# A change to a kernel

A Trainium2 kernel in raw Bass. Each change is traced through the code before it is run; then its result is given, and at the end why.

## The inputs

From the reference program:

~~~python
D_MODEL = 1024
BATCH = 1
SEQ = 256
DEPTH = 1
GRID_W = 64
CTX_LEN = 256
CHUNK = 128
RET_HEADS = 4
RET_DK = 128
RET_DV = 128
ML_HEADS = 4
ML_DH = 128
RET_W = RET_HEADS * RET_DK
RET_VW = RET_HEADS * RET_DV
ML_W = ML_HEADS * ML_DH
N_ML_GATES = 4 * ML_HEADS
FFN_HIDDEN = -((-8 * D_MODEL) // (3 * 256)) * 256
ROPE_BASE = 10000.0
EPS = 1e-6
IN_WIDTHS = (RET_W, RET_W, RET_VW, RET_VW, ML_W, ML_W, ML_W, ML_W, N_ML_GATES, D_MODEL, D_MODEL)
IN_COLS = sum(IN_WIDTHS)
DEPTH_2 = 2
NORM_EPS = 1e-6
NEG_INF = -1e30
A_HEADS = 8
A_KV_HEADS = 2
A_HEAD_DIM = 64
WINDOW = 128
A_BLOCK = 128
B_WIDTH = 512
B_GROUPS = 4
B_CHUNK = 128
C_HEADS = 8
C_Q_LORA = 384
C_KV_LORA = 256
C_NOPE = 64
C_ROPE = 32
C_V = 64
C_BLOCK = 128
D_WIDTH = 512
D_CONV = 3
N_EXPERTS = 16
EXPERT_FF = 1024
EC_FACTOR = 2
A_Q_W = A_HEADS * A_HEAD_DIM
A_KV_W = A_KV_HEADS * A_HEAD_DIM
EVEN_CTX_COLS = 2 * A_KV_W
EVEN_IN = EVEN_CTX_COLS + A_Q_W + 2 * B_WIDTH
EVEN_OUT = A_Q_W + B_WIDTH
def setup_inputs(seed=0):
    out = dict(first_inputs(seed))
    for name, value in second_inputs(seed + 1).items():
        if name != "x":
            out[name + "_2"] = value
    return out
def setup_inputs(seed=0):
    import zlib
    import numpy as np
    out = dict(_drawn_inputs(seed))
    spreads = {}
    factors = {'norm1_gain': 4.389,
     'norm2_gain': 7.098,
     'mod_b_2': 3.621,
     'norm2_g_2': 3.657,
     'ev_sink_2': 8.0,
     'ev_sgu_norm_g_2': 5.561,
     'ev_sgu_b_2': 2.891,
     'od_q_norm_g_2': 8.0,
     'od_w_uq_2': 2.916,
     'od_kv_norm_g_2': 8.0}
    for name, (base, spread) in spreads.items():
        noise = np.random.default_rng([zlib.crc32(name.encode()), seed]).standard_normal(out[name].shape)
        drawn = base * np.exp(spread * noise) if base else spread * noise
        out[name] = jnp.asarray(drawn.astype(out[name].dtype))
    for name, factor in factors.items():
        out[name] = (out[name] * factor).astype(out[name].dtype)
    return out
~~~

## The kernel

This version passes the check below. Parts that the changes do not touch are left out, as marked.

~~~python
from contextlib import ExitStack
import concourse.bass as bass
import numpy as np
from concourse import mybir
F32 = mybir.dt.float32
ACT = mybir.ActivationFunctionType
ALU = mybir.AluOpType
AX = mybir.AxisListType.X
P = 128
D = 1024
KD = D // P
N = 256
TC = N // P
# ... lines 14 to 21 left out
AH = 8
# ... lines 23 to 25 left out
C_ID, C_LE, C_GE, C_ONE, C_SWAP, C_SEL, C_IOTA, C_PICK, C_END = 0, 128, 256, 384, 512, 640, 644, 676, 680
R_TS, R_ST, R_T1, R_TR, R_COS, R_SIN, R_SF, R_SB, R_END = 0, 256, 512, 768, 1024, 1280, 1536, 1538, 1540
M_COS, M_SIN, M_SWAP, M_HI, M_LO, M_END = 0, 256, 512, 640, 768, 896
# ... lines 29 to 31 left out
V_EVB, V_KV, V_QN, V_CONV = 240, 244, 246, 249
V_LG, V_SINK, V_GB, V_END = 261, 269, 277, 278
def rope_table(per_head, heads):
# ... lines 35 to 42 left out
    return (np.tile(np.concatenate([cos, cos]), (heads, 1)),
            np.tile(np.concatenate([-sin, sin]), (heads, 1)))
# ... lines 45 to 89 left out
def weight_blocks(w):
    out = []
    def w8(name, a, c0, width):
        out.append((name, width, k_major(a, c0, width)))
# ... lines 94 to 110 left out
    for b in range(KF // 2):
        both = np.concatenate([w_f[:, FFN * s + 256 * b:FFN * s + 256 * b + 256] for s in range(2)], axis=1)
        w8(f"fi{b}", both, 0, 512)
        w8(f"b{b}", m_w[0], 512 * b, 512)
    w8("b11", m_w[0], 512 * 11, 512)
    for b in range(KD):
        w8(f"fo{b}", w["w_ffn_out"][0], P * b, P)
# ... lines 118 to 127 stand in the diff
    w8("ocq", od, 288, 384)
    w8("ogb", od, 672, 512)
    w8("ukv", w["od_w_ukv_2"][0], 0, D)
    w8("uq", w["od_w_uq_2"][0], 0, 768)
    w8("ogc", od, 1184, 512)
    w8("ohh", od, 1696, 512)
    for b in range(2):
        w8(f"oo{b}", w["od_w_out_2"][0], 512 * b, 512)
# ... lines 136 to 141 left out
    return np.stack(parts, axis=2).reshape(DEPTH2, E, 6, P, 4 * FF)
def vector_columns(w):
    out = np.zeros((P, V_END), np.float32)
    for at, name in ((V_BADA, "b_ada"), (V_BM, "mod_b_2"), (V_N1, "norm1_gain"), (V_N2, "norm2_gain"),
                     (V_FG, "final_gain"), (V_C, "c"), (V_CC, "c_ctx"), (V_M1, "norm1_g_2"), (V_M2, "norm2_g_2"),
                     (V_FG2, "final_g_2"), (V_C2, "c_2"), (V_CC2, "c_ctx_2"), (V_EVB, "ev_sgu_b_2"),
                     (V_KV, "od_kv_norm_g_2"), (V_QN, "od_q_norm_g_2"), (V_CONV, "od_conv_w_2")):
# ... lines 149 to 156 left out
def gate_columns(w):
# ... lines 158 to 163 left out
    return out.reshape(P, KD * 128)
def laid_out(w):
    out = {"vectors": vector_columns(w), "gates": gate_columns(w), "experts": expert_blocks(w)}
    for name in ("x", "ctx", "ctx_2"):
        out[name] = feature_major(w[name][0])
    named_blocks = weight_blocks(w)
# ... lines 170 to 175 stand in the diff
class Jobs:
    def __init__(self, banks, filled, drained):
# ... lines 178 to 180 left out
    def new(self, job, late=False):
        assert job not in self.place, job
        if late:
            b, self.next_late = self.next_late, 4 + (self.next_late - 3) % 4
        else:
            b, self.next_bank = self.next_bank, (self.next_bank + 1) % 8
        self.turns[b] += 1
        self.place[job] = (b, self.turns[b])
        return self.turns[b]
    def at(self, job):
        return self.place[job]
    def bank(self, job):
        return self.banks[:, self.at(job)[0], :]
    def is_free(self, job):
        b, turn = self.at(job)
        return self.drained[b], turn - 1
    def fills(self, job):
        return self.filled[self.at(job)[0]], 1
    def is_filled(self, job):
        b, turn = self.at(job)
        return self.filled[b], turn
    def is_drained(self, job):
        b, turn = self.at(job)
        return self.drained[b], turn
class Lane:
    def __init__(self, jobs, own, flag):
        self.jobs, self.own, self.flag = jobs, own, flag
        self.n, self.raised, self.last = 0, {}, None
    def steps(self):
        self.n += 1
        self.last = (self.own, self.n)
        return self.own, 1
    def raises(self, name):
        self.raised[name] = self.raised.get(name, 0) + 1
        self.last = (self.flag(name), self.raised[name])
        return self.flag(name), 1
    def frees(self, job):
        self.last = self.jobs.is_drained(job)
        return self.last[0], 1
def two_blocks(nc, t, widths, out):
    with ExitStack() as ctx:
        def sb(name, cols):
            return ctx.enter_context(nc.sbuf_tensor(name, [P, cols], F32))
        semaphores = {}
        def flag(name):
            if name not in semaphores:
                semaphores[name] = ctx.enter_context(nc.semaphore(name))
            return semaphores[name]
# ... lines 229 to 232 left out
        hT = ctx.enter_context(nc.sbuf_tensor("hT", [P, 2, KD, N], F32))
        const = sb("const", C_END)
        phase = sb("phase", R_END)
        vec = sb("vec", V_END)
        mod = ctx.enter_context(nc.sbuf_tensor("mod", [P, 3, 48, 2], F32))
# ... lines 238 to 240 left out
        small = sb("small", 232)
        banks = ctx.enter_context(nc.psum_tensor("banks", [P, 8, 512], F32))
        def carve(at, *shape):
            n = int(np.prod(shape))
            assert at + n <= 16384, (at, shape)
            v = arena[:, at:at + n]
            if len(shape) == 1:
                return v
            names = "abcd"[:len(shape)]
            return v.rearrange(f"p ({' '.join(names)}) -> p {' '.join(names)}",
                               **dict(zip(names[1:], shape[1:])))
        ident = const[:, C_ID:C_ID + P]
# ... lines 253 to 256 left out
        hlat, hctx = hT[:, 0], hT[:, 1]
        eps = small[:, 0:1]
# ... lines 259 to 265 stand in the diff
        neg_mc = small[:, 36:37]
        mc_rep = small[:, 40:104]
        src_ret = small[:, 104:120].rearrange("p (d s h) -> p d s h", d=2, s=2)
# ... lines 269 to 275 stand in the diff
        k_src = [[carve(1024 * (2 * m + d), TC, 512) for d in range(2)] for m in range(2)]
        vc_r = carve(4096, TC, 512)
# ... lines 278 to 297 left out
        yT = hctx
        sig_r, sig_m = carve(0, KD, N), carve(2048, KD, N)
        merged = carve(4096, KD, N)
        f_g = carve(6160, KF, N)
# ... lines 302 to 318 stand in the diff
        x_g = carve(14336, 512)
        x_gT = carve(14848, 512)
        x_sil = carve(15360, 512)
        sel_of = [hT[:].rearrange("p a b c -> p (a b c)")[:, 1024 * s:1024 * s + 1024]
# ... lines 323 to 348 left out
        blocks, at = [], 0
# ... lines 350 to 354 left out
        place, before, landed = {}, {}, {}
# ... lines 356 to 378 left out
        jobs = Jobs(banks, filled, drained)
# ... lines 380 to 385 left out
        def flat(a):
            names = "abcd"[:len(a.shape) - 1]
            return a.rearrange(f"p {' '.join(names)} -> p ({' '.join(names)})") if len(names) > 1 else a
        def columns(a, n):
            return a.unsqueeze(2).broadcast_to((a.shape[0], a.shape[1], n))
# ... lines 391 to 399 stand in the diff
        def _(eng):
            mm = nc.tensor.matmul
            def used(name, job):
                last_job[name] = job
            def turn(job, pieces):
                o = jobs.bank(job)
                for at, src in pieces:
                    k = src.shape[0]
                    m = src.shape[1]
                    ins = nc.tensor.transpose(o[0:m, at:at + k], src, ident[0:k, 0:k])
                return ins
# ... lines 411 to 476 left out
            def project(pieces, first=()):
                for j, (dst, terms) in enumerate(pieces):
                    for i, (a, b) in enumerate(terms):
                        if j == 0:
                            for name in first:
                                scaled(name, i)
                        ins = mm(dst, a, b, start=(i == 0), stop=(i == len(terms) - 1))
                return ins
            def token_major(o, s, c, w):
                return [(o[:, :], [(hT[:, s, k, P * c:P * c + P], w[:, k, :]) for k in range(KD)])]
# ... lines 487 to 735 left out
            def conv_inputs(n, a):
# ... lines 737 to 742 left out
                project([(o[:, N * j:N * j + N],
# ... lines 744 to 777 stand in the diff
            eng.wait_ge(*arrives("ekv"))
            w = slot("ekv", 256)
            if jobs.new("e_k") > 1:
                eng.wait_ge(*jobs.is_free("e_k"))
            o = jobs.bank("e_k")
            project([(o[:, :], [(w[:, k, 0:P], hT[:, :, k, :]) for k in range(KD)])],
                    first=["h3_1", "h3_0"]).then_inc(*jobs.fills("e_k"))
            if jobs.new("e_v") > 1:
                eng.wait_ge(*jobs.is_free("e_v"))
# ... lines 787 to 793 left out
            for j in range(4):
                job = f"e_q{j}"
# ... lines 796 to 798 left out
                for k in range(KD):
                    for half in range(2):
                        ins = mm(o[64 * half:64 * half + 64, :], w[:, k, 64 * (j + 4 * half):64 * (j + 4 * half) + 64],
# ... lines 802 to 809 stand in the diff
                    if jobs.new("esw0") > 1:
                        eng.wait_ge(*jobs.is_free("esw0"))
                    o = jobs.bank("esw0")
                    mm(o[:, 0:N], swapA, e_k[:, 0:N], start=True, stop=True).then_inc(*jobs.fills("esw0"))
                    for a in range(2):
                        eng.wait_ge(*jobs.is_drained(f"e_q{2 * a + 1}"))
# ... lines 816 to 818 left out
                        mm(o[:, :], swapA, e_q[:, 2 * a:2 * a + 2, 0:N], start=True, stop=True).then_inc(*jobs.fills(f"esw{a + 1}"))
                eng.wait_ge(*arrives(n))
                w = slot(n, 512)
                for c in range(4):
                    job = f"{n}{c}"
# ... lines 824 to 861 stand in the diff
                for a in range(4):
                    job = f"eo{4 * b + a}"
# ... lines 864 to 870 stand in the diff
                    sum_squares(f"r{l}", s)
                eng.wait_ge(flag("router_in"), 16)
# ... lines 873 to 937 left out
            def experts(l, G):
# ... lines 939 to 946 left out
                for e in range(E):
# ... lines 948 to 980 left out
                    for half, w in stage_in(2):
                        for k in range(4):
                            kk = 4 * half + k
                            for q in range(G):
                                ins = mm(banks[M * q:M * q + M, 3, 0:W], gT[:, kk % (W // P), kk // (W // P), :],
                                         w[:, k, W * q:W * q + W], start=(kk == 0), stop=(kk == 7),
                                         skip_group_check=True)
# ... lines 988 to 1082 left out
            eng.wait_ge(flag("kr_copied_by_pool"), 1)
            for a in range(4):
# ... lines 1085 to 1100 stand in the diff
                w = slot(f"oo{b}", 512)
                for a in range(2):
# ... lines 1103 to 1106 left out
                    project([(o[:, N * j:N * j + N],
# ... lines 1108 to 1114 left out
        def _(eng):
# ... lines 1116 to 1141 left out
            eng.dma_start(phase[:], t["const_ret"]).then_inc(flag("ret_consts_in"), 16)
            eng.dma_start(flat(mg_w), t["gates"]).then_inc(flag("gate_weights_in"), 16)
            for name in names[4:]:
                if before[name] == "m_up":
                    eng.wait_ge(*jobs.is_filled(last_job["m_up"]))
                    eng.dma_start(flat(cT[:]), t["ctx_2"]).then_inc(flag("ctx2_in"), 16)
                    eng.dma_start(phase[:, 0:M_END], t["const_even"]).then_inc(flag("even_consts_in"), 16)
# ... lines 1149 to 1154 stand in the diff
                release(name)
                load(name)
            for a in range(2):
                eng.wait_ge(flag("out_normed"), 4 * a + 4)
                eng.dma_start(out[:, 1024 * a:1024 * a + 1024],
                              flat(xT[:, 4 * a:4 * a + 4, :])).then_inc(flag("out_written"), 16)
# ... lines 1161 to 1165 left out
        def _(eng):
# ... lines 1167 to 1189 left out
            def affine(s, L, c, which, hname):
                for k in range(KD // 2):
                    ins = A(hT[:, s, k, :], hT[:, s, k, :], ACT.Identity, scale=gainA[:, s, k:k + 1],
                            bias=shift_of(L, which, c, k))
                ins.then_inc(*act.raises(hname))
            def scale_shift(tag, s, L, c, which, hname):
                for a in range(4):
                    eng.wait_ge(flag(f"{tag}_divided{s}"), a + 1)
                    A(hT[:, s, 2 * a, :], hT[:, s, 2 * a, :], ACT.Identity, scale=gainA[:, s, 2 * a:2 * a + 1],
                      bias=shift_of(L, which, c, 2 * a)).then_inc(*act.raises(hname))
# ... lines 1200 to 1280 left out
            for h in range(HEADS):
                if h >= 2:
                    eng.wait_ge(*jobs.is_filled(f"ro{h - 2}"))
                for d in range(2):
                    eng.wait_ge(*act.last)
                    A(q_ret[:, h % 2, d, :], phase[:, (R_T1, R_TR)[d]:(R_T1, R_TR)[d] + N], ACT.Exp,
                               scale=lg[:, 4 * d + h:4 * d + h + 1]).then_inc(*act.raises("ret_decay"))
# ... lines 1288 to 1290 left out
            def ml_exps(h):
                if h >= 2:
                    eng.wait_ge(*jobs.is_filled(f"mo{h - 2}1"))
                for d in range(2):
# ... lines 1295 to 1298 left out
                    A(q_ml[:, h % 2, d, :], o[:, 0:N], ACT.Exp, scale=-1.0,
                                bias=mc_rep[:, 32 * d + h:32 * d + h + 1]).then_inc(*act.frees(job))
# ... lines 1301 to 1326 left out
            for b in range(4):
                for a in range(2):
                    eng.wait_ge(*jobs.is_filled(f"bg{b}{a}"))
                    o = jobs.bank(f"bg{b}{a}")
                    dst = (sig_r, sig_m)[b // 2][:, 4 * (b % 2) + 2 * a:4 * (b % 2) + 2 * a + 2, :]
# ... lines 1332 to 1356 left out
            squares(0, xT, [[f"fo{2 * a}", f"fo{2 * a + 1}"] for a in range(4)])
# ... lines 1358 to 1388 stand in the diff
                        o = jobs.bank(f"{n}{a}")
                        A(flat(o_hh[:, 2 * a:2 * a + 2, :]), o[:, :], ACT.Copy).then_inc(*act.frees(f"{n}{a}"))
# ... lines 1391 to 1393 left out
            eng.wait_ge(*jobs.is_filled("e_k"))
            o = jobs.bank("e_k")
            A(e_k, o[:, :], ACT.Copy).then_inc(*act.frees("e_k"))
            for j in range(4):
                eng.wait_ge(*jobs.is_filled(f"e_q{j}"))
# ... lines 1399 to 1416 stand in the diff
                for s in streams:
# ... lines 1418 to 1421 left out
                A(logit[:, 0:32 * len(streams)], logit[:, 0:32 * len(streams)], ACT.Exp).then_inc(*act.raises("router_exp"))
# ... lines 1423 to 1507 left out
            for a in range(4):
                eng.wait_ge(*jobs.is_filled(f"oq{a}"))
                o = jobs.bank(f"oq{a}")
                A(flat(o_q[0:96, 2 * a:2 * a + 2, :]), o[0:96, :], ACT.Copy).then_inc(*act.frees(f"oq{a}"))
            for a in range(2):
                eng.wait_ge(*jobs.is_filled(f"ogc{a}"))
                o = jobs.bank(f"ogc{a}")
                A(flat(o_gc[:, 2 * a:2 * a + 2, :]), o[:, :], ACT.Copy).then_inc(*act.frees(f"ogc{a}"))
# ... lines 1516 to 1525 stand in the diff
            stds("out", 0)
        @block.vector
        def _(eng):
            dve = Lane(jobs, flag("dve_done"), flag)
            V = nc.vector
            TT, TS, STT = V.tensor_tensor, V.tensor_scalar, V.scalar_tensor_tensor
# ... lines 1532 to 1539 left out
            def mod_sum(l, b):
                g, at = mod_place[l, b]
# ... lines 1542 to 1556 left out
            def mods_placed(g):
# ... lines 1558 to 1562 left out
                bias = vec[:, v:v + 4 * n]
                dst = mod[:, L, 4 * members[0]:4 * members[0] + 4 * n, :]
# ... lines 1565 to 1623 left out
            def raise_after(name):
                eng.wait_ge(*dve.last)
                V.tensor_copy(small[:, 225:226], eps).then_inc(*dve.raises(name))
# ... lines 1627 to 1875 left out
            for b in range(KD):
                eng.wait_ge(*jobs.is_filled(f"fo{b}"))
                o = jobs.bank(f"fo{b}")
                STT(xT[:, b, :], o[:, 0:N], mod[:, 0, 40 + b, 0:1], xT[:, b, :], ALU.mult, ALU.add).then_inc(*dve.frees(f"fo{b}"))
# ... lines 1880 to 1884 left out
                if b == 3:
# ... lines 1886 to 1949 stand in the diff
            o = jobs.bank("e_v")
            V.tensor_copy(flat(e_v), o[:, :]).then_inc(*dve.frees("e_v"))
            eng.wait_ge(flag("even_consts_in"), 16)
            cosA, sinA = phase[:, M_COS:M_COS + N], phase[:, M_SIN:M_SIN + N]
            def rope_sum(job, x, j, count, name, rows=slice(0, P)):
# ... lines 1955 to 1960 left out
                else:
                    eng.wait_ge(*dve.last)
                    TT(o, o, sinA[rows, :], ALU.mult).then_inc(*dve.steps())
# ... lines 1964 to 1966 left out
                TT(x, x, o2, ALU.add).then_inc(*dve.frees(job))
                raise_after(f"rope_{name}")
# ... lines 1969 to 1988 stand in the diff
                for s, x in enumerate((xT, cT)):
                    ins = STT(x[:, n, :], o[:, N * s:N * s + N], mod[:, 1, 16 + n, s:s + 1], x[:, n, :],
                              ALU.mult, ALU.add)
                ins.then_inc(*dve.frees(f"eo{n}"))
# ... lines 1993 to 2138 left out
            TT(o[64:96, 0:N], o[64:96, 0:N], sinA[64:96, :], ALU.mult).then_inc(*dve.steps())
            eng.wait_ge(flag("cos_kr"), 1)
            eng.wait_ge(*dve.last)
            TT(o_kr[64:96, 0:N], o_kr[64:96, 0:N], o[64:96, 0:N], ALU.add).then_inc(*dve.frees("osk"))
            raise_after("kr_roped")
            eng.wait_ge(*dve.last)
            V.tensor_copy(o_k[64:96, 0:4, :], over(o_kr[64:96, :], 4)).then_inc(*dve.steps())
# ... lines 2146 to 2153 stand in the diff
            experts(1, 4)
            normalise_gain("out", V_FG2, "out_normed")
        @block.gpsimd
        def _(eng):
            pool = Lane(jobs, flag("pool_done"), flag)
            G = nc.gpsimd
            G.memset(small[:], 0.0).then_inc(*pool.steps())
# ... lines 2161 to 2263 left out
~~~

## The check

Each version is built for the chip and then run in the instruction-level simulator with its race detector on. The run must end, and the outputs must be finite and agree with the reference within bounds. A version can fail by a data race, a semaphore race, a deadlock, NaN or inf, wrong values, a read of memory that it has not written, or a refusal by the build. The simulator fills memory that was never written with NaN and refuses most reads of bytes that still belong to an earlier tile.

## Change 1, to the kernel above

~~~diff
--- before.py
+++ after.py
@@ -118,10 +118,12 @@
     ev = w["ev_w_in_2"][0]
     w8("ekv", ev, 0, 256)
     w8("eq", ev, 256, 512)
+    w8("ew", ev, 1280, 512)
     w8("eu", ev, 768, 512)
-    w8("ew", ev, 1280, 512)
+    pairs = [64 * h + d for j in range(4) for h in (j, j + 4) for d in range(64)]
+    eo = np.concatenate([w["ev_w_out_2"][0][pairs], w["ev_w_out_2"][0][512:]])
     for b in range(2):
-        w8(f"eo{b}", w["ev_w_out_2"][0], 512 * b, 512)
+        w8(f"eo{b}", eo, 512 * b, 512)
     out += [(f"x0_{i}", None, None) for i in range(6 * E)]
     od = w["od_w_in_2"][0]
     w8("ock", od, 0, 288)
@@ -170,6 +172,7 @@
     out["weights"] = np.concatenate([a.reshape(-1) for _, _, a in named_blocks if a is not None])
     out["router"] = np.concatenate([k_major(w["router_w_2"][l], 0, E) for l in range(DEPTH2)], axis=1)
     out["sgu_gain"] = np.ascontiguousarray(w["ev_sgu_norm_g_2"])
+    out["sgu_bias"] = np.ascontiguousarray(w["ev_sgu_b_2"].reshape(1, 512))
     out["sgu_w"] = w["ev_sgu_w_2"][0].transpose(2, 0, 1).reshape(P, 512)
     widths = [(name, width, 0 if a is None else a.shape[1]) for name, width, a in named_blocks]
     return {name: np.ascontiguousarray(a) for name, a in out.items()}, widths
@@ -259,7 +262,7 @@
         lg = small[:, 8:16]
         lg_raw = vec[:, V_LG:V_LG + 8]
         sink = vec[:, V_SINK:V_SINK + AH]
-        nsm = small[:, 24:32]
+        neg_sink = small[:, 24:32]
         gate_bias = vec[:, V_GB:V_GB + 1]
         mc = small[:, 34:35]
         total = small[:, 35:36]
@@ -269,7 +272,7 @@
         gainA = small[:, 120:136].rearrange("p (s k) -> p s k", s=2)
         segs = small[:, 136:152]
         dn = small[:, 152:160].rearrange("p (a d) -> p a d", a=4)
-        att = small[:, 160:192].rearrange("p (a b) -> p a b", a=8)
+        att = small[:, 160:192].rearrange("p (a b) -> p a b", a=4)
         lnst = small[:, 192:216].rearrange("p (c a) -> p c a", a=6)
         rt4 = small[:, 216:224].rearrange("p (a b) -> p a b", a=2)
         mx8 = small[:, 224:232]
@@ -302,17 +305,20 @@
         f_sil = carve(12320, 2, N)
         e_k, e_q, e_v = carve(0, 512), carve(512, 4, 512), carve(2560, 4, P)
         e_u, e_w = carve(3072, 4, 512), carve(5120, 4, 512)
-        e_o = carve(7168, 4, 512)
+        e_p = carve(7168, 2, 2, 512)
         e_cat = carve(9216, KD, 512)
-        e_p, e_pT = carve(13312, 2, 512), carve(14336, 2, 4, P)
+        e_pT = [carve(13312 + 1024 * i, 2, 4, P) for i in range(2)]
+        e_diag = hctx.rearrange("p k n -> p (k n)")[:, 0:512].rearrange("p (a y n) -> p a y n", a=2, y=2)
+        e_bias = hctx.rearrange("p k n -> p (k n)")[:, 512:1024].rearrange("p (g n) -> p g n", g=4)
         e_gain = carve(15360, 512)
         e_ws = carve(15872, 4, P)
         o_k, o_q, o_v = carve(0, AH, 512), carve(4096, AH, N), carve(6144, 4, 512)
         o_ckv, o_cq, o_sq = carve(8192, 2, 512), carve(9216, 3, N), carve(9984, 2, 512)
         o_kr = carve(11008, 512)
         o_gb, o_gc, o_hh = (carve(11520 + 1024 * i, 4, N) for i in range(3))
-        o_o = carve(8192, TC, 512)
-        o_p, o_pT = carve(9216, 2, 512), carve(10240, 2, 4, P)
+        o_p = carve(8192, 2, 2, 512)
+        o_pT = [carve(10240, 2, 4, P), carve(14592, 2, 4, P)]
+        o_diag = carve(15616, 2, 2, P)
         o_cat = hctx
         tokens_of = carve(8192, 4, D)
         GT = [carve(12288, 4, N), carve(13312, 4, N)]
@@ -391,9 +397,9 @@
         def over(a, n):
             return a.unsqueeze(1).broadcast_to((a.shape[0], n, a.shape[1]))
         block = ctx.enter_context(nc.Block())
-        A_TILES = [(0, c, h) for c in range(TC) for h in range(AH)]
-        C_TILES = [(1, c, h) for c in range(TC) for h in range(AH)]
-        EVEN_TILES, ODD_TILES = A_TILES + C_TILES, A_TILES
+        EVEN_TILES = [(s, j, c) for s in range(2) for j in range(4) for c in range(TC)]
+        ODD_TILES = [(0, j, c) for j in range(4) for c in range(TC)]
+        PV_BEHIND = 3
         CONV_AT = {0: ("ohh", 0), 2: ("ohh", 1)}
         MODL = {"a": 0, "b": 1, "c": 2}
         @block.tensor
@@ -744,34 +750,62 @@
                           [(w[:, k, P * (2 * a + j):P * (2 * a + j) + P], hlat[:, k, :])
                            for k in range(KD)]) for j in range(2)]).then_inc(*jobs.fills(job))
                 used(n, job)
-            def attention(tag, tiles, scores, values):
+            def gate_product(g):
+                job = f"em{g}"
+                if jobs.new(job) > 1:
+                    eng.wait_ge(*jobs.is_free(job))
+                o = jobs.bank(job)
+                project([(o[:, P * c:P * c + P], [(e_w[:, c, P * g:P * g + P], e_ws[:, g, :])])
+                         for c in range(4)]).then_inc(*jobs.fills(job))
+            def attention(tag, tiles, p, pT, diag, scores, values):
                 T = len(tiles)
-                for i in range(T + 3):
+                for i in range(T + PV_BEHIND):
                     if i < T:
-                        s, c, h = tiles[i]
-                        job = f"{tag}_s{i}"
-                        if jobs.new(job) > 1:
+                        s, j, c = tiles[i]
+                        for y in range(2):
+                            job = f"{tag}_s{i}{y}"
+                            if jobs.new(job) > 1:
+                                eng.wait_ge(*jobs.is_free(job))
+                        for y in range(2):
+                            job = f"{tag}_s{i}{y}"
+                            a, b = scores(s, c, j, y)
+                            mm(jobs.bank(job)[:, 0:b.shape[-1]], a, b, start=True, stop=True).then_inc(*jobs.fills(job))
+                    if 2 <= i < T + 2:
+                        n = i - 2
+                        kc = 4 if tiles[n][0] == 0 else 2
+                        eng.wait_ge(flag(f"diagonal_{tag}"), n + 1)
+                        for y in range(2):
+                            job = f"{tag}_t{n}{y}"
+                            if jobs.new(job) > 1:
+                                eng.wait_ge(*jobs.is_free(job))
+                            o = jobs.bank(job)
+                            for q in range(kc):
+                                ins = mm(o[:, P * q:P * q + P], p[:, n % 2, y, P * q:P * q + P], diag[:, n % 2, y, :],
+                                         start=True, stop=True)
+                            ins.then_inc(*jobs.fills(job))
+                    if i >= PV_BEHIND:
+                        n = i - PV_BEHIND
+                        s, j, c = tiles[n]
+                        kc = 4 if s == 0 else 2
+                        job = f"{tag}_o{n // 2}"
+                        if c == 0 and jobs.new(job) > 1:
                             eng.wait_ge(*jobs.is_free(job))
                         o = jobs.bank(job)
-                        a, b = scores(s, c, h)
-                        mm(o[:, 0:b.shape[-1]], a, b, start=True, stop=True).then_inc(*jobs.fills(job))
-                    if 2 <= i < T + 2:
-                        j = i - 2
-                        kc = 4 if tiles[j][0] == 0 else 2
-                        eng.wait_ge(*jobs.is_drained(f"{tag}_s{j}"))
-                        if jobs.new(f"{tag}_t{j}") > 1:
-                            eng.wait_ge(*jobs.is_free(f"{tag}_t{j}"))
-                        turn(f"{tag}_t{j}", [(P * q, att_p[:, j % 2, P * q:P * q + P]) for q in range(kc)]).then_inc(*jobs.fills(f"{tag}_t{j}"))
-                    if i >= 3:
-                        j = i - 3
-                        s, c, h = tiles[j]
-                        eng.wait_ge(*jobs.is_drained(f"{tag}_t{j}"))
-                        job = f"{tag}_o{j}"
-                        if jobs.new(job) > 1:
-                            eng.wait_ge(*jobs.is_free(job))
-                        o = jobs.bank(job)
-                        kc = range(4) if s == 0 else range(2)
-                        project([(o[:, 0:64], [(att_pT[:, j % 2, q, :], values(s, q, h)) for q in kc])]).then_inc(*jobs.fills(job))
+                        for y in range(2):
+                            eng.wait_ge(*jobs.is_drained(f"{tag}_t{n}{y}"))
+                        for q in range(kc):
+                            for y in range(2):
+                                ins = mm(o[64 * y:64 * y + 64, P * c:P * c + P], values(s, q, j, y), pT[n % 2][:, y, q, :],
+                                         start=(q == 0), stop=(q == kc - 1), skip_group_check=True)
+                        if c == 0:
+                            ins.then_inc(flag(f"first_half_{tag}"), 1)
+                        else:
+                            ins.then_inc(*jobs.fills(job))
+                    if tag == "ea" and 9 <= i < 13:
+                        if i == 9:
+                            eng.wait_ge(flag("sgu_v"), 4)
+                            eng.wait_ge(flag("ws_in"), 16)
+                        gate_product(i - 9)
                     if tag == "oa" and i in CONV_AT:
                         conv_inputs(*CONV_AT[i])
             sum_squares("e1", 0)
@@ -802,8 +836,8 @@
                                  hT[:, :, k, :], start=(k == 0), stop=(k == KD - 1), skip_group_check=True)
                 ins.then_inc(*jobs.fills(job))
             used("eq", job)
-            for n in ("eu", "ew"):
-                if n == "ew":
+            for n in ("ew", "eu"):
+                if n == "eu":
                     eng.wait_ge(flag("even_consts_in"), 16)
                     swapA = phase[:, M_SWAP:M_SWAP + P]
                     eng.wait_ge(*jobs.is_drained("e_k"))
@@ -824,38 +858,18 @@
                     if jobs.new(job) > 1:
                         eng.wait_ge(*jobs.is_free(job))
                     o = jobs.bank(job)
-                    project(token_major(o, c // 2, c % 2, w)).then_inc(*jobs.fills(job))
+                    if n == "ew":
+                        project(token_major(o, c // 2, c % 2, w)).then_inc(*jobs.fills(job))
+                    else:
+                        project([(o[:, :], [(w[:, k, P * c:P * c + P], hT[:, :, k, :]) for k in range(KD)])]).then_inc(*jobs.fills(job))
                 used(n, job)
             eng.wait_ge(flag("rope_even"), 3)
             eng.wait_ge(*jobs.is_drained("e_v"))
-            att_p, att_pT = e_p, e_pT
-            def e_scores(s, c, h):
-                r = 64 * (h // 4)
-                return (e_q[r:r + 64, h % 4, N * s + P * c:N * s + P * c + P],
-                        e_k[r:r + 64, N * s:512])
-            attention("ea", EVEN_TILES, e_scores,
-                      lambda s, q, h: e_v[:, 2 * s + q, 64 * (h // 4):64 * (h // 4) + 64])
-            eng.wait_ge(flag("sgu_v"), 4)
-            eng.wait_ge(flag("ws_in"), 16)
-            for c in range(4):
-                job = f"em{c}"
-                if jobs.new(job) > 1:
-                    eng.wait_ge(*jobs.is_free(job))
-                o = jobs.bank(job)
-                project([(o[:, P * g:P * g + P], [(e_ws[:, g, :], e_w[:, c, P * g:P * g + P])])
-                                 for g in range(4)]).then_inc(*jobs.fills(job))
-            for c in range(4):
-                eng.wait_ge(flag("att_out_even"), 1)
-                if jobs.new(f"ect{c}0") > 1:
-                    eng.wait_ge(*jobs.is_free(f"ect{c}0"))
-                turn(f"ect{c}0", [(P * j, e_o[:, c, P * j:P * j + P]) for j in range(4)]).then_inc(*jobs.fills(f"ect{c}0"))
-                eng.wait_ge(*jobs.is_drained(f"em{c}"))
-                if jobs.new(f"ect{c}1") > 1:
-                    eng.wait_ge(*jobs.is_free(f"ect{c}1"))
-                turn(f"ect{c}1", [(P * j, e_u[:, c, P * j:P * j + P]) for j in range(4)]).then_inc(*jobs.fills(f"ect{c}1"))
-            for c in range(4):
-                for y in range(2):
-                    eng.wait_ge(*jobs.is_drained(f"ect{c}{y}"))
+            def e_scores(s, c, j, y):
+                return (e_q[64 * y:64 * y + 64, j, N * s + P * c:N * s + P * c + P],
+                        e_k[64 * y:64 * y + 64, N * s:512])
+            attention("ea", EVEN_TILES, e_p, e_pT, e_diag, e_scores,
+                      lambda s, q, j, y: e_v[:, 2 * s + q, 64 * y:64 * y + 64])
             for b in range(2):
                 eng.wait_ge(*arrives(f"eo{b}"))
                 w = slot(f"eo{b}", 512)
@@ -864,7 +878,16 @@
                     if jobs.new(job) > 1:
                         eng.wait_ge(*jobs.is_free(job))
                     o = jobs.bank(job)
-                    project([(o[:, :], [(w[:, k, P * a:P * a + P], e_cat[:, k, :]) for k in range(KD)])]).then_inc(*jobs.fills(job))
+                    order = (4, 5, 6, 7, 0, 1, 2, 3)
+                    for i, k in enumerate(order):
+                        if b == 0 and a == 0:
+                            if k >= 4:
+                                eng.wait_ge(*jobs.is_drained(f"em{k - 4}"))
+                            else:
+                                eng.wait_ge(*jobs.is_drained(f"ea_o{k}"))
+                                eng.wait_ge(*jobs.is_drained(f"ea_o{4 + k}"))
+                        ins = mm(o[:, :], w[:, k, P * a:P * a + P], e_cat[:, k, :], start=(i == 0), stop=(i == 7))
+                    ins.then_inc(*jobs.fills(job))
                 used(f"eo{b}", job)
             def routed(l, streams, hname):
                 for s in streams:
@@ -1085,16 +1108,11 @@
                 eng.wait_ge(*jobs.is_drained(f"ok{a}"))
             for c in range(4):
                 eng.wait_ge(*jobs.is_drained(f"ov{c}"))
-            att_p, att_pT = o_p, o_pT
-            attention("oa", ODD_TILES, lambda s, c, h: (o_q[0:96, h, P * c:P * c + P], o_k[0:96, h, :]),
-                      lambda s, q, h: o_v[:, q, 64 * h:64 * h + 64])
-            eng.wait_ge(flag("att_out_odd"), 1)
-            for c in range(TC):
-                if jobs.new(f"oct{c}") > 1:
-                    eng.wait_ge(*jobs.is_free(f"oct{c}"))
-                turn(f"oct{c}", [(P * j, o_o[:, c, P * j:P * j + P]) for j in range(4)]).then_inc(*jobs.fills(f"oct{c}"))
-            for c in range(TC):
-                eng.wait_ge(*jobs.is_drained(f"oct{c}"))
+            attention("oa", ODD_TILES, o_p, o_pT, o_diag,
+                      lambda s, c, j, y: (o_q[0:96, 2 * j + y, P * c:P * c + P], o_k[0:96, 2 * j + y, :]),
+                      lambda s, q, j, y: o_v[:, q, 64 * (2 * j + y):64 * (2 * j + y) + 64])
+            for j in range(4):
+                eng.wait_ge(*jobs.is_drained(f"oa_o{j}"))
             eng.wait_ge(flag("conv"), 1)
             for b in range(2):
                 eng.wait_ge(*arrives(f"oo{b}"))
@@ -1149,6 +1167,9 @@
                     eng.dma_start(e_gain, t["sgu_gain"].broadcast_to((P, 512))).then_inc(flag("gain_in"), 16)
                     eng.dma_start(flat(e_ws), t["sgu_w"]).then_inc(flag("ws_in"), 16)
                     eng.dma_start(phase[:, 1024:1024 + P * DEPTH2], t["router"]).then_inc(flag("router_in"), 16)
+                if name == "x0_0":
+                    eng.wait_ge(*jobs.is_filled("eu3"))
+                    eng.dma_start(flat(e_bias), t["sgu_bias"].broadcast_to((P, 512))).then_inc(flag("bias_in"), 16)
                 if name == "ock":
                     eng.wait_ge(flag("att_out_even"), 1)
                     eng.dma_start(phase[:, 0:M_END], t["const_odd"]).then_inc(flag("odd_consts_in"), 16)
@@ -1358,31 +1379,32 @@
             stds("nf", 0)
             def attention(tag, tiles, p, pT, scale, with_sink):
                 T = len(tiles)
-                for i in range(T + 3):
-                    if 2 <= i < T + 2:
-                        j = i - 2
-                        eng.wait_ge(*jobs.is_filled(f"{tag}_t{j}"))
-                        o = jobs.bank(f"{tag}_t{j}")
-                        kc = 4 if tiles[j][0] == 0 else 2
-                        if j >= 2:
-                            eng.wait_ge(*jobs.is_filled(f"{tag}_o{j - 2}"))
-                        A(pT[:, j % 2, 0:kc, :], o[:, 0:P * kc].rearrange("p (k n) -> p k n", n=P), ACT.Copy).then_inc(*act.frees(f"{tag}_t{j}"))
+                for i in range(T + 2):
+                    if i >= 2:
+                        n = i - 2
+                        kc = 4 if tiles[n][0] == 0 else 2
+                        if n >= 2:
+                            if n % 2 == 0:
+                                eng.wait_ge(flag(f"first_half_{tag}"), n // 2)
+                            else:
+                                eng.wait_ge(*jobs.is_filled(f"{tag}_o{(n - 2) // 2}"))
+                        for y in range(2):
+                            job = f"{tag}_t{n}{y}"
+                            eng.wait_ge(*jobs.is_filled(job))
+                            A(pT[n % 2][:, y, 0:kc, :], jobs.bank(job)[:, 0:P * kc].rearrange("p (k n) -> p k n", n=P),
+                              ACT.Copy).then_inc(*act.frees(job))
                     if i < T:
-                        s, c, h = tiles[i]
+                        s, j, c = tiles[i]
                         w = 512 if s == 0 else N
-                        eng.wait_ge(*jobs.is_filled(f"{tag}_s{i}"))
-                        o = jobs.bank(f"{tag}_s{i}")
-                        if i >= 2:
-                            eng.wait_ge(*jobs.is_filled(f"{tag}_t{i - 2}"))
+                        a = att[:, i % 4, :]
                         eng.wait_ge(flag(f"neg_max_{tag}"), i + 1)
                         if with_sink:
-                            A(att[:, i % 8, 3:4], sink[:, h:h + 1], ACT.Exp, bias=att[:, i % 8, 1:2]).then_inc(*act.steps())
-                        A(p[:, i % 2, 0:w], o[:, 0:w], ACT.Exp, bias=att[:, i % 8, 1:2], scale=scale,
-                                    accum_out=att[:, i % 8, 2:3]).then_inc(*act.frees(f"{tag}_s{i}"))
-                    if tag == "ea" and i == 24:
-                        eng.wait_ge(flag("sgu_var"), 1)
-                        eng.wait_ge(*act.last)
-                        A(lnst[:, :, 2], lnst[:, :, 2], ACT.Sqrt, scale=1.0 / 512, bias=eps).then_inc(*act.raises("sgu_std"))
+                            A(a[:, 6:8], a[:, 6:8], ACT.Exp).then_inc(*act.steps())
+                        for y in range(2):
+                            job = f"{tag}_s{i}{y}"
+                            eng.wait_ge(*jobs.is_filled(job))
+                            A(p[:, i % 2, y, 0:w], jobs.bank(job)[:, 0:w], ACT.Exp, bias=a[:, 2 + y:3 + y], scale=scale,
+                              accum_out=a[:, 4 + y:5 + y]).then_inc(*act.frees(job))
                     if tag == "oa" and i in CONV_AT:
                         n, a = CONV_AT[i]
                         eng.wait_ge(*jobs.is_filled(f"{n}{a}"))
@@ -1399,18 +1421,17 @@
                 o = jobs.bank(f"e_q{j}")
                 A(e_q[:, j, :], o[:, :], ACT.Copy).then_inc(*act.frees(f"e_q{j}"))
             for c in range(4):
+                eng.wait_ge(*jobs.is_filled(f"ew{c}"))
+                o = jobs.bank(f"ew{c}")
+                A(e_w[:, c, :], o[:, :], ACT.Gelu_apprx_tanh, accum_out=lnst[:, c, 0:1]).then_inc(*act.frees(f"ew{c}"))
+            for c in range(4):
                 eng.wait_ge(*jobs.is_filled(f"eu{c}"))
                 o = jobs.bank(f"eu{c}")
                 A(e_u[:, c, :], o[:, :], ACT.Gelu_apprx_tanh).then_inc(*act.frees(f"eu{c}"))
-            for c in range(4):
-                eng.wait_ge(*jobs.is_filled(f"ew{c}"))
-                o = jobs.bank(f"ew{c}")
-                A(e_w[:, c, :], o[:, :], ACT.Gelu_apprx_tanh, accum_out=lnst[:, c, 0:1]).then_inc(*act.frees(f"ew{c}"))
+            eng.wait_ge(flag("sgu_var"), 1)
+            eng.wait_ge(*act.last)
+            A(lnst[:, :, 2], lnst[:, :, 2], ACT.Sqrt, scale=1.0 / 512, bias=eps).then_inc(*act.raises("sgu_std"))
             attention("ea", EVEN_TILES, e_p, e_pT, 64.0 ** -0.5, True)
-            for c in range(4):
-                eng.wait_ge(*jobs.is_filled(f"ect{c}0"))
-                o = jobs.bank(f"ect{c}0")
-                A(e_cat[:, 0:4, P * c:P * c + P], o[:, :].rearrange("p (j n) -> p j n", n=P), ACT.Copy).then_inc(*act.frees(f"ect{c}0"))
             def routed(l, streams, tag, L, hname, residuals):
                 for s in streams:
                     squares(s, (xT, cT)[s], residuals)
@@ -1516,10 +1537,6 @@
             eng.wait_ge(flag("q_normed"), 1)
             eng.wait_ge(*jobs.is_filled("oq3"))
             attention("oa", ODD_TILES, o_p, o_pT, 96.0 ** -0.5, False)
-            for c in range(TC):
-                eng.wait_ge(*jobs.is_filled(f"oct{c}"))
-                o = jobs.bank(f"oct{c}")
-                A(o_cat[:, 0:4, P * c:P * c + P], o[:, :].rearrange("p (j n) -> p j n", n=P), ACT.Copy).then_inc(*act.frees(f"oct{c}"))
             routed(1, (0,), "r1", 2, "h6", [[f"oo{a}"] for a in range(4)])
             experts(1, 4)
             squares(0, xT, [[f"cb103{n}"] for n in range(4)])
@@ -1886,64 +1903,80 @@
                     gains(1, 1, 1, 1, V_M1)
                     scale_shift("e1", 1, cT, 1, 0, "h3_1_v")
             normalise_gain("nf", V_FG, "x1_ready")
-            def sgu_norm(i):
-                if i == 17:
-                    eng.wait_ge(flag("gain_in"), 16)
-                    eng.wait_ge(*jobs.is_drained("ew3"))
-                    eng.wait_ge(*dve.last)
-                    TS(lnst[:, :, 1], lnst[:, :, 0], -1.0 / 512, None, ALU.mult).then_inc(*dve.steps())
-                if 18 <= i < 22:
-                    c = i - 18
+            def sgu_variance():
+                eng.wait_ge(*jobs.is_drained("ew3"))
+                eng.wait_ge(*dve.last)
+                TS(lnst[:, :, 1], lnst[:, :, 0], -1.0 / 512, None, ALU.mult).then_inc(*dve.steps())
+                for c in range(4):
                     eng.wait_ge(*dve.last)
                     TS(e_w[:, c, :], e_w[:, c, :], lnst[:, c, 1:2], None, ALU.add).then_inc(*dve.steps())
                     eng.wait_ge(*dve.last)
                     STT(e_cat[:, 0, :], e_w[:, c, :], 1.0, e_w[:, c, :], ALU.mult, ALU.mult, accum_out=lnst[:, c, 2:3]).then_inc(*dve.steps())
-                if i == 22:
-                    raise_after("sgu_var")
-                if i == 26:
-                    eng.wait_ge(flag("sgu_std"), 1)
-                    eng.wait_ge(*dve.last)
-                    V.reciprocal(lnst[:, :, 3], lnst[:, :, 2]).then_inc(*dve.steps())
-                if 26 <= i < 30:
-                    c = i - 26
+                raise_after("sgu_var")
+            def sgu_scaled():
+                eng.wait_ge(flag("gain_in"), 16)
+                eng.wait_ge(flag("sgu_std"), 1)
+                eng.wait_ge(*dve.last)
+                V.reciprocal(lnst[:, :, 3], lnst[:, :, 2]).then_inc(*dve.steps())
+                for c in range(4):
                     eng.wait_ge(*dve.last)
                     STT(e_w[:, c, :], e_w[:, c, :], lnst[:, c, 3:4], e_gain, ALU.mult, ALU.mult).then_inc(*dve.raises("sgu_v"))
-            def attention(tag, tiles, scale, mask, with_sink, dst):
+            def gated_unit(g):
+                eng.wait_ge(*jobs.is_filled(f"em{g}"))
+                o = jobs.bank(f"em{g}")
+                o3 = o[:, :].rearrange("p (c n) -> p c n", c=4)
+                if g == 0:
+                    eng.wait_ge(flag("bias_in"), 16)
+                eng.wait_ge(*dve.last)
+                TT(o3, o3, over(e_bias[:, g, :], 4), ALU.add).then_inc(*dve.steps())
+                eng.wait_ge(*dve.last)
+                TT(e_cat[:, 4 + g, :], o[:, :], e_u[:, g, :], ALU.mult).then_inc(*dve.frees(f"em{g}"))
+            def attention(tag, tiles, scale, mask, with_sink, diag, dst):
                 T = len(tiles)
-                for i in range(T + 4):
+                for i in range(T + PV_BEHIND + 1):
                     if i < T:
-                        s, c, h = tiles[i]
-                        eng.wait_ge(*jobs.is_filled(f"{tag}_s{i}"))
-                        o = jobs.bank(f"{tag}_s{i}")
+                        s, j, c = tiles[i]
                         w = 512 if s == 0 else N
-                        a = att[:, i % 8, :]
-                        if mask and s == 0:
-                            at, m = mask[c]
+                        a = att[:, i % 4, :]
+                        for y in range(2):
+                            eng.wait_ge(*jobs.is_filled(f"{tag}_s{i}{y}"))
+                            o = jobs.bank(f"{tag}_s{i}{y}")
+                            if mask and s == 0:
+                                at, m = mask[c]
+                                eng.wait_ge(*dve.last)
+                                TT(o[:, at:at + P], o[:, at:at + P], m, ALU.add).then_inc(*dve.steps())
                             eng.wait_ge(*dve.last)
-                            TT(o[:, at:at + P], o[:, at:at + P], m, ALU.add).then_inc(*dve.steps())
+                            V.tensor_reduce(a[:, y:y + 1], o[:, 0:w], AX, ALU.max).then_inc(*dve.steps())
                         eng.wait_ge(*dve.last)
-                        V.tensor_reduce(a[:, 0:1], o[:, 0:w], AX, ALU.max).then_inc(*dve.steps())
+                        if with_sink:
+                            STT(a[:, 2:4], a[:, 0:2], -scale, neg_sink[:, j:j + 5:4], ALU.mult, ALU.min).then_inc(*dve.steps())
+                            eng.wait_ge(*dve.last)
+                            TT(a[:, 6:8], a[:, 2:4], sink[:, j:j + 5:4], ALU.add).then_inc(*dve.raises(f"neg_max_{tag}"))
+                        else:
+                            TS(a[:, 2:4], a[:, 0:2], -scale, None, ALU.mult).then_inc(*dve.raises(f"neg_max_{tag}"))
+                    if 1 <= i <= T:
+                        n = i - 1
+                        a = att[:, n % 4, :]
+                        for y in range(2):
+                            eng.wait_ge(*jobs.is_drained(f"{tag}_s{n}{y}"))
                         if with_sink:
                             eng.wait_ge(*dve.last)
-                            TS(a[:, 0:1], a[:, 0:1], scale, sink[:, h:h + 1], ALU.mult, ALU.max).then_inc(*dve.steps())
+                            TT(a[:, 4:6], a[:, 4:6], a[:, 6:8], ALU.add).then_inc(*dve.steps())
                         eng.wait_ge(*dve.last)
-                        TS(a[:, 1:2], a[:, 0:1], -1.0 if with_sink else -scale, None, ALU.mult).then_inc(*dve.raises(f"neg_max_{tag}"))
-                    if i >= 4:
-                        j = i - 4
-                        s, c, h = tiles[j]
-                        a = att[:, j % 8, :]
-                        eng.wait_ge(*jobs.is_drained(f"{tag}_s{j}"))
-                        if with_sink:
-                            eng.wait_ge(*dve.last)
-                            TT(a[:, 2:3], a[:, 2:3], a[:, 3:4], ALU.add).then_inc(*dve.steps())
+                        V.reciprocal(a[:, 0:2], a[:, 4:6]).then_inc(*dve.steps())
+                        if n >= 2:
+                            eng.wait_ge(*jobs.is_filled(f"{tag}_t{n - 2}1"))
                         eng.wait_ge(*dve.last)
-                        V.reciprocal(a[:, 0:1], a[:, 2:3]).then_inc(*dve.steps())
-                        eng.wait_ge(*jobs.is_filled(f"{tag}_o{j}"))
-                        o = jobs.bank(f"{tag}_o{j}")
-                        eng.wait_ge(*dve.last)
-                        TS(dst[:, 2 * s + c, 64 * h:64 * h + 64], o[:, 0:64], a[:, 0:1], None, ALU.mult).then_inc(*dve.frees(f"{tag}_o{j}"))
-                    if tag == "ea":
-                        sgu_norm(i)
+                        TT(diag[:, n % 2, :, :], over(ident, 2), columns(a[:, 0:2], P), ALU.mult).then_inc(*dve.raises(f"diagonal_{tag}"))
+                    if i > PV_BEHIND and (i - PV_BEHIND) % 2 == 0:
+                        g = (i - PV_BEHIND) // 2 - 1
+                        s, j, c = tiles[2 * g]
+                        eng.wait_ge(*jobs.is_filled(f"{tag}_o{g}"))
+                        V.tensor_copy(dst[:, j, N * s:N * s + N], jobs.bank(f"{tag}_o{g}")[:, 0:N]).then_inc(*dve.frees(f"{tag}_o{g}"))
+                    if tag == "ea" and i == 2:
+                        sgu_scaled()
+                    if tag == "ea" and 10 <= i < 14:
+                        gated_unit(i - 10)
             gains(0, 1, 0, 1, V_M1)
             scale_shift("e1", 0, xT, 1, 0, "h3_0_v")
             eng.wait_ge(*jobs.is_filled("e_v"))
@@ -1969,20 +2002,12 @@
             rope_sum("esw0", e_k[:, 0:N], 1, 1, "even")
             for a in range(2):
                 rope_sum(f"esw{a + 1}", e_q[:, 2 * a:2 * a + 2, 0:N], 2, a + 2, "even")
+            sgu_variance()
+            eng.wait_ge(*dve.last)
+            TS(neg_sink, sink, -1.0, None, ALU.mult).then_inc(*dve.steps())
             attention("ea", EVEN_TILES, 64.0 ** -0.5,
-                      [(P, phase[:, M_HI:M_HI + P]), (0, phase[:, M_LO:M_LO + P])], True, e_o)
+                      [(P, phase[:, M_HI:M_HI + P]), (0, phase[:, M_LO:M_LO + P])], True, e_diag, e_cat)
             raise_after("att_out_even")
-            for c in range(4):
-                eng.wait_ge(*jobs.is_filled(f"em{c}"))
-                o = jobs.bank(f"em{c}")
-                for g in range(4):
-                    u = e_u[:, c, P * g:P * g + P]
-                    ins = STT(u, o[:, P * g:P * g + P], vec[:, V_EVB + g:V_EVB + g + 1], u, ALU.add, ALU.mult)
-                ins.then_inc(*dve.frees(f"em{c}"))
-            for c in range(4):
-                eng.wait_ge(*jobs.is_filled(f"ect{c}1"))
-                o = jobs.bank(f"ect{c}1")
-                V.tensor_copy(e_cat[:, 4:8, P * c:P * c + P], o[:, :].rearrange("p (j n) -> p j n", n=P)).then_inc(*dve.frees(f"ect{c}1"))
             for n in range(KD):
                 eng.wait_ge(*jobs.is_filled(f"eo{n}"))
                 o = jobs.bank(f"eo{n}")
@@ -2146,8 +2171,7 @@
             raise_after("kr_copied")
             for a in range(4):
                 rope_sum(f"osq{a}", o_q[0:96, 2 * a:2 * a + 2, :], 2, a + 1, "odd", slice(0, 96))
-            attention("oa", ODD_TILES, 96.0 ** -0.5, None, False, o_o)
-            raise_after("att_out_odd")
+            attention("oa", ODD_TILES, 96.0 ** -0.5, None, False, o_diag, o_cat)
             for a in range(4):
                 residual(f"oo{a}", xT, 2 * a, 2, 2, 0)
             routed(1, (0,), "r1", 2)
~~~

### Trace

**Step 1. The diff in order.**
- Weights: `ew` moves ahead of `eu`; `eo` rows 0..511 are permuted to head pairs (j, j+4); `sgu_bias` is added.
- Names: `nsm` becomes `neg_sink`; `att` becomes 4 slots of 8 columns.
- Carves: `e_p` is [2,2,512]; `e_pT` and `o_pT` are lists; `e_diag` and `e_bias` sit in `hctx`; `e_o` and `o_o` go; `o_diag` is new.
- Tiles become (s, j, c), 16 even and 8 odd; `PV_BEHIND = 3`.
- PE: `gate_product` (jobs `em0..3`) moves inside attention. Scores take two banks per tile, transposes become products with a diagonal, and the output job `o{n // 2}` serves two tiles. The `ect`/`oct` turns go. `eu` is made feature-major, and `eo` contracts 4..7 first.
- Sync queue: a bias DMA before `x0_0`.
- ACT: attention reordered, `ew` before `eu`, sqrt before attention, `ect`/`oct` copies removed.
- DVE: `sgu_norm` is split, `gated_unit` added, attention rewritten, tail copies removed.

**Step 2. Space and layout.** `e_p` ends at 7168+2048 = 9216, where `e_cat` starts; `e_cat` ends at 13312. `e_pT` fills 13312..15359, and `e_gain` starts at 15360. `o_p` ends at 10240; `o_pT[0]` ends at 11264, reaching past 11008 into `o_kr` (11008..11519). The old `o_pT` at `carve(10240, 2, 4, P)` covered the same range. The ordering of `o_kr` against the first ACT copy needs its readers: `V.tensor_copy(o_k[64:96, 0:4, :], ...)` is followed by `raise_after("kr_copied")` before attention on DVE, and PE waits for `kr_copied_by_pool` before it issues. `o_pT[1]` is 14592..15615, after `o_hh` (ends 14591), and `o_diag` ends at 16127, below 16384. These fit.

**Step 3. `e_diag` and `e_bias` over `hctx`.** PE reads `hT[:, :, k, :]` for `eu` up to `eu3`. The bias DMA waits `jobs.is_filled("eu3")`. The first diagonal is written in DVE trip 1 after `is_drained("ea_s00")`; that score matmul follows `eu3` on PE, and the TensorE page has matmuls complete in program order. The bias reader waits `flag("bias_in"), 16`. Both are ordered.

**Step 4. Operand legality on the new DVE lines.** `neg_sink[:, j:j+5:4]` for j=3 gives columns 3 and 7, in range of 8. `TS(neg_sink, sink, -1.0, ...)` writes it before attention, with `eng.wait_ge(*dve.last)` between. `TT(o3, o3, over(...))` has one PSUM input and one SBUF input, within the one-PSUM-input rule of the Trainium skill's PSUM page. The diagonal product reads two SBUF operands from partition 0.

**Step 5. Does ACT reuse `pT` and `p` safely?** For n=2, the wait is `first_half` ≥ 1, raised by tile 0. For n=3 it is `o0` filled, raised by tile 1. For n=14, `first_half` ≥ 7 is tile 12. These match pT[n % 2]. `p[:, i % 2]` is rewritten in trip i after the same trip has waited for both `t{i-2}` fills. For `diag`, DVE waits for `t{n-2}1`, the later of the two. All hold.

**Step 6. Output halves in one bank.** The two y products write partitions 0..63 and 64..127, so they have separate quadrants. The c=1 start clears bits only, after the c=0 sums are finished. DVE reads only after the c=1 fill. Values stay intact.

**Step 7. When is each output drained?** In DVE, `if i > PV_BEHIND and (i - PV_BEHIND) % 2 == 0` gives g = (i-3)//2 - 1: i=5 drains `o0`, i=7 `o1`, i=9 `o2`, i=11 `o3`, i=19 `o7`. The copy stands after that same trip's score work, which begins with `eng.wait_ge(*jobs.is_filled(f"{tag}_s{i}{y}"))`. So a score bank in trip i must not depend on the output drained in trip i. Question: does the eight-bank rotation ever give one to the other?

**Step 8. Rotation before the gate jobs.** Numbering jobs from `s00` = 1: trip 3 is s30 9, s31 10, t10 11, t11 12, o0 13. Trip 4 is 14 to 17; trip 5 is s50 18, s51 19, t30 20, t31 21, o1 22. A job takes the bank of the job eight earlier. `t31` (21) takes `o0` (13). PE waits there for DVE trip 5, but s50 and s51 are already filled by then, and DVE trip 5 needs only `s4` drained and `t21` and `o0` filled as well, all reachable. So DVE drains `o0` and PE goes on. The same holds at trip 7 and at trip 9, where `t71` takes `o2`.

**Step 9. Rotation with the gate jobs.** From trip 9, `if tag == "ea" and 9 <= i < 13` adds one allocation per trip, after the output job. Counting from `o3`, allocated in trip 9 since tile 6 is (0,3,0) with c=0:
- trip 9: o3 at k, em0 at k+1;
- trip 10: s100 k+2, s101 k+3, t80 k+4, t81 k+5, and no output because tile 7 has c=1; em1 k+6;
- trip 11: s110 k+7, s111 k+8.

`new` without `late` does `(self.next_bank + 1) % 8`, and none of these calls passes `late`. Hence `s111` has the bank of `o3`, and `is_free` demands `drained[b]` at turn-1, which counts `o3`'s drain.

**Step 10. Following that wait.** PE trip 11 runs the first loop over y, with `eng.wait_ge(*jobs.is_free(job))` for both `s110` and `s111`, before either score matmul. `o3` is filled in PE trip 10 by tile 7, so that is not the obstacle. Its drain is the `V.tensor_copy(dst[:, j, ...])` in DVE trip 11. DVE trip 11 first waits for `ea_s110` filled, which PE cannot issue until `o3` is drained. Could DVE drain `o3` in trip 10? At i=10, (10-3) % 2 = 1, so no. Could another engine drain it? ACT frees only the `s` and `t` jobs in the even attention. PE and DVE wait on each other, and no other increment can raise that bank's count.

**Step 11. Is trip 11 reached?** `em0` takes `s81`, `em1` takes `t70`, both freed by ACT by trip 9. `s100` and `s101` take `t60` and `t61`, freed in ACT trip 8. `t80` and `t81` take `s90` and `s91`, freed in ACT trip 9. `sgu_v` ≥ 4 comes from `sgu_scaled` in DVE trip 2, after ACT's `sgu_std`, which precedes its attention. `gated_unit(0)` in DVE trip 10 waits for `em0`, filled in PE trip 9. Nothing stops earlier.

**Step 12. Remaining places.** The odd attention adds conv jobs only in trips 0 and 2, before any output job, so step 8's pattern applies there. The `eo` waits name `em` and `ea_o` jobs that exist. Whether left-out lines still wait on the removed `att_out_odd` cannot be seen.

**Step 13. Weighing.** Layout, operands and buffer reuse closed. The bank rotation did not: in trip 11 of the even attention, PE waits for `o3`'s drain while DVE waits for `s110` before making that drain. It depends on program order alone, so every schedule meets it. The forecast is a deadlock.

Verdict before the run: it deadlocks (chance of passing: 3 in 100).

### Result

The version deadlocked.

~~~text
DeadlockException: Deadlock detected!
simulate(): machine quiescent with 20 timeline(s) still parked — deadlock:
  Core 0: ACT waits for PE, PE waits for ACT.
  Core 0: ACT is stuck at I-7393 (Activation, kernel.py:1394): psum_filled_0 (Sem100) is 28 and must be >= 29. PE I-2203 (Matmult, kernel.py:783) would add 1, but comes 4 instructions after I-2198, where PE is stuck; 19 more instructions would add to it.
  Core 0: PE is stuck at I-2198 (Matmult, kernel.py:772): psum_drained_7 (Sem115) is 26 and must be >= 27. ACT I-7401 (Activation, kernel.py:1406) would add 1, but comes 4 instructions after I-7393, where ACT is stuck; 33 more instructions would add to it.
  Core 
~~~

## Trying a fix

Steps 9 and 10 found this fault. PE at line 772 awaits psum_drained_7 for `ea_s111`, the bank of `ea_o3`; ACT at line 1394 awaits psum_filled_0, `ea_t90`. The named ACT I-7401 drains `s111` itself. The message is cut before DVE. DVE must drain outputs before awaiting scores, also for `o4`.

~~~diff
--- before.py
+++ after.py
@@ -1935,4 +1935,9 @@
                 T = len(tiles)
                 for i in range(T + PV_BEHIND + 1):
+                    if i > PV_BEHIND and (i - PV_BEHIND) % 2 == 0:
+                        g = (i - PV_BEHIND) // 2 - 1
+                        s, j, c = tiles[2 * g]
+                        eng.wait_ge(*jobs.is_filled(f"{tag}_o{g}"))
+                        V.tensor_copy(dst[:, j, N * s:N * s + N], jobs.bank(f"{tag}_o{g}")[:, 0:N]).then_inc(*dve.frees(f"{tag}_o{g}"))
                     if i < T:
                         s, j, c = tiles[i]
@@ -1969,9 +1974,4 @@
                         eng.wait_ge(*dve.last)
                         TT(diag[:, n % 2, :, :], over(ident, 2), columns(a[:, 0:2], P), ALU.mult).then_inc(*dve.raises(f"diagonal_{tag}"))
-                    if i > PV_BEHIND and (i - PV_BEHIND) % 2 == 0:
-                        g = (i - PV_BEHIND) // 2 - 1
-                        s, j, c = tiles[2 * g]
-                        eng.wait_ge(*jobs.is_filled(f"{tag}_o{g}"))
-                        V.tensor_copy(dst[:, j, N * s:N * s + N], jobs.bank(f"{tag}_o{g}")[:, 0:N]).then_inc(*dve.frees(f"{tag}_o{g}"))
                     if tag == "ea" and i == 2:
                         sgu_scaled()
~~~

Each output drained at the head of DVE trip i was filled in PE trip i-1, which needs nothing from DVE trip i. So `s111` gets `o3`'s bank and `s131` gets `o4`'s; `em1` is freed in DVE trip 11, before PE trip 12 needs it. The instructions keep their counts. Remaining risk is a fault hidden behind the deadlock, in the later gate work or in the odd attention, whose left-out neighbours cannot be checked; a pass is likelier than not. Chance of passing: 79 in 100.

The patched version passed the check.

The pass confirms that copying outputs before the score wait ends the deadlock; it was not run on a chip. The patch cures the fault and keeps the change's work; only the place of the output copy in a DVE trip changes, from after the score reduction and the diagonal product to before them, in both attentions. "DVE must drain outputs before awaiting scores" is too strong: taking the gate jobs out of the attention loop would also keep `s111` off `o3`'s bank (not run).

## Why change 1 failed

The rule comes from the kernel's code: `new` without `late` rotates modulo 8 and `is_free` asks for `turn - 1`, so a job waits for the drain of the job eight allocations earlier. Before the change, three jobs per trip put that reuse of an output's bank two trips after the DVE trip that drained it. The waits are real semaphore waits that nothing satisfies, the first cause of hangs in the Trainium skill's page on debugging hangs, so a chip would hang too (not run).

The trace in hindsight. The trace's forecast was right, and steps 9 and 10 decided it; both hold. Step 12's odd-attention claim rested on left-out `conv_inputs` lines, and its `att_out_odd` doubt on unseen lines. The patched version passes with the `att_out_odd` raise still gone, which settles that doubt. The patch also moves the output copies of the odd attention, so its pass does not test step 12's first claim with the copies in their old place. The same collision would have returned in trip 13, where `s131` takes `o4`'s bank (not run); the patch moves that drain as well.

To carry over. When jobs are added to a rotating PSUM bank allocation inside a software pipeline, number the allocations through the trips that add them and on until every bank has been reused after the last added job (here eight allocations more), and check that no bank's previous drain stands behind a wait, on the draining engine, for work that the allocating engine issues only after that drain.
